# A change to a kernel

A Trainium2 kernel in raw Bass. Each change is traced through the code before it is run; then its result is given, and at the end why.

## The inputs

From the reference program:

~~~python
D_MODEL = 1024
BATCH = 1
SEQ = 512
DEPTH = 1
MEM_LEN = 256
MIX_WIDTH = D_MODEL
HGRN_WIDTH = MIX_WIDTH // 2
MLSTM_WIDTH = MIX_WIDTH - HGRN_WIDTH
HGRN_HEADS = 4
HGRN_HEAD_DIM = HGRN_WIDTH // HGRN_HEADS
MLSTM_HEADS = 4
MLSTM_HEAD_DIM = MLSTM_WIDTH // MLSTM_HEADS
CONV_WIDTH = 5
XATTN_HEADS = 4
XATTN_HEAD_DIM = D_MODEL // XATTN_HEADS
D_FF = 4 * D_MODEL
CHUNK = 64
NORM_EPS = 1e-6
MLSTM_FGATE_BIAS = 3.0
IN_SPLITS = (HGRN_WIDTH, HGRN_WIDTH, HGRN_WIDTH, HGRN_WIDTH, HGRN_WIDTH,
             MLSTM_WIDTH, MLSTM_WIDTH, MLSTM_WIDTH, MLSTM_WIDTH,
             MLSTM_HEADS, MLSTM_HEADS, MLSTM_HEADS, MLSTM_HEADS)
D_IN = 5 * HGRN_WIDTH + 4 * MLSTM_WIDTH + 4 * MLSTM_HEADS
ATT_HEADS = 8
ATT_KV_HEADS = 2
ATT_HEAD_DIM = 64
ATT_GROUP = ATT_HEADS // ATT_KV_HEADS
ATT_Q_DIM = ATT_HEADS * ATT_HEAD_DIM
ATT_KV_DIM = ATT_KV_HEADS * ATT_HEAD_DIM
WINDOW = 128
ATT_BLOCK = 128
ROPE_DIM = ATT_HEAD_DIM // 4
ROPE_THETA = 500000.0
GLA_HEADS = 4
EPS = 1e-6
def setup_inputs(seed=0):
    out = dict(first_inputs(seed))
    for name, value in second_inputs(seed + 1).items():
        if name != "x":
            out[name + "_2"] = value
    return out
def setup_inputs(seed=0):
    import zlib
    import numpy as np
    out = dict(_drawn_inputs(seed))
    spreads = {}
    factors = {'norm_xattn': 7.923,
     'norm_mem': 4.104,
     'mlstm_conv_b': 5.558,
     'attn_sink_2': 57.519,
     'norm_ple_2': 3.007}
    for name, (base, spread) in spreads.items():
        noise = np.random.default_rng([zlib.crc32(name.encode()), seed]).standard_normal(out[name].shape)
        drawn = base * np.exp(spread * noise) if base else spread * noise
        out[name] = __import__('jax').numpy.asarray(drawn.astype(out[name].dtype))
    for name, factor in factors.items():
        out[name] = (out[name] * factor).astype(out[name].dtype)
    return out
~~~

## The kernel

This version passes the check below. Parts that the changes do not touch are left out, as marked.

~~~python
from contextlib import ExitStack
from itertools import chain
import numpy as np
import concourse.bass as bass
from concourse import mybir
ALU = mybir.AluOpType
ACT = mybir.ActivationFunctionType
F32 = mybir.dt.float32
F32R = mybir.dt.float32r
I32 = mybir.dt.int32
AX = mybir.AxisListType
P = 128
S = 512
D = 1024
ST = S // P
KT = D // P
# ... lines 17 to 35 left out
STAGES = [("norm_mix", KT), ("proj_h", 20), ("gz", 1), ("hgrn", HG_OPS, LEFT), ("proj_m", 16, RIGHT),
# ... lines 37 to 42 left out
          ("proj_v", 8, RIGHT), ("alpha", 8, LEFT), ("gatt", 8, RIGHT), ("yatt", 8), ("gla", GLA_OPS, LEFT),
          ("proj_r", 8 + 8, RIGHT), ("turn_gla", KT, LEFT),
# ... lines 45 to 47 left out
COLUMNS = ((("norm_mix", "norm_mix", 0, 8), ("norm_xattn", "norm_xattn", 0, 8), ("norm_mem", "norm_mem", 0, 8), ("norm_mlp", "norm_mlp", 0, 8),
            ("norm_mix_2", "norm_mix_2", 0, 8), ("norm_ffn_2", "norm_ffn_2", 0, 8), ("norm_ple_2", "norm_ple_2", 0, 8),
            ("b_qf", "b_in", 0, 12), ("b_mqk", "b_in", 2560, 8), ("conv_w", "mlstm_conv_w", 0, 40), ("conv_b", "mlstm_conv_b", 0, 8)),
           (("mix_g", "hgrn_norm", 0, 4), ("mix_g2", "mlstm_norm", 0, 4), ("gla_g", "gla_norm_2", 0, 8),
            ("bias_f", "gla_gate_bias_fwd_2", 0, 4), ("bias_b", "gla_gate_bias_bwd_2", 0, 4)))
BASE, BANK, USE = {}, [], []
_uses = [0] * 8
for _name, _count, *_where in STAGES:
    BASE[_name] = len(BANK)
    _where = _where[0] if _where else tuple(range(8))
    for _i in range(_count):
        BANK.append(_where[_i % len(_where)])
        USE.append(_uses[BANK[-1]])
        _uses[BANK[-1]] += 1
def program(nc, A, out):
    ctx = ExitStack()
    with ctx:
        build(nc, ctx, A, out)
def build(nc, ctx, A, out):
    def sb(name, shape, dt=F32):
        return ctx.enter_context(nc.sbuf_tensor(name, shape, dt))
    x_keep = nc.dram_tensor("x_keep", (S, D), F32, kind="Internal").ap()
    p_keep = nc.dram_tensor("p_keep", (P, 8 * 512), F32, kind="Internal").ap()
    def sem(name):
        return ctx.enter_context(nc.semaphore(name))
    arena_at = -(-nc.sbuf_base // 32) * 32
    arena = sb("arena", [P, ARENA])
    arena_r = nc.alloc_sbuf_tensor_at("arena_r", [P, ARENA], F32R, offset=arena_at)
    X = sb("X", [P, ST, D])
    shared_at = -(-nc.sbuf_base // 32) * 32
    shared = sb("shared", [P, 4 * PANEL])
# ... lines 79 to 81 left out
    ident = sb("ident", [P, P])
    ones = sb("ones", [P, S])
    chunk_mask = sb("chunk_mask", [P, 4 * CW])
    levels_m = sb("levels_m", [P, 2, len(LEVELS), 64])
    tri = sb("tri", [P, 3, P])
# ... lines 87 to 92 stand in the diff
    class Area:
        def __init__(self, at=0, of=None):
            self.at, self.of = at, arena if of is None else of
        def take(self, *dims):
            n = int(np.prod(dims))
            a = self.of[:, self.at:self.at + n]
            self.at += n
            assert self.at <= ARENA, self.at
            if len(dims) == 1:
                return a
            names = "abcdef"[:len(dims)]
            return a.rearrange(f"p ({' '.join(names)}) -> p {' '.join(names)}", **dict(zip(names, dims)))
    bank_full = [sem(f"bank_full{i}") for i in range(8)]
    bank_free = [sem(f"bank_free{i}") for i in range(8)]
    panels_full = [sem(f"panels_full{i}") for i in range(RING // 2)]
    raw_full = [sem(f"raw_full{i}") for i in range(4)]
    stage_end = sem("stage_end")
    sems = {}
    def S_(name):
        if name not in sems:
            sems[name] = sem(name)
        return sems[name]
# ... lines 115 to 120 left out
    def bank_written(eng, n):
        eng.wait_ge(bank_full[BANK[n]], USE[n] + 1)
    def bank_take(eng, n):
        bank_written(eng, n)
# ... lines 125 to 127 left out
    def bank_done(eng, n):
        eng.wait_ge(bank_free[BANK[n]], USE[n] + 1)
    def release_own(eng, ins, n):
        bank_release(ins, n)
        bank_done(eng, n)
    class Chain:
        def __init__(self, eng, name):
            self.eng, self.sem, self.n = eng, sem(name), 0
        def __call__(self, ins):
            self.n += 1
            ins.then_inc(self.sem, 1)
            self.eng.wait_ge(self.sem, self.n)
            return ins
    met = []
    class Stages:
        def __init__(self, eng):
            self.eng, self.n = eng, 0
            met.append(self)
        def __call__(self):
            self.n += 1
            self.eng.drain().then_inc(stage_end, 1)
            self.eng.wait_ge(stage_end, 4 * self.n)
    panels, parts = [], []
    PB = {}
    own_signals = split_count = 0
    part_used = sem("part_used")
    def add(w, c0, n, base, groups=4, k0=0, kt=KT, closes=True, split=True):
        nonlocal own_signals, split_count
        count = min(4, kt)
        kp = kt // count
        first = len(parts)
        for q in range(count):
            last = closes and q == count - 1
            src = w[0, (k0 + q * kp) * P:(k0 + (q + 1) * kp) * P, c0:c0 + n].rearrange("(k p) n -> p k n", p=P)
# ... lines 162 to 165 left out
            parts.append(dict(src=src, kp=kp, n=n, k0=q * kp, split=split_count if split else 0,
                              bank=base + groups - 1 if last else None, signal=own_signals))
        panels.append(dict(parts=range(first, len(parts)), base=base, groups=groups, closes=closes))
    def stage(name, w, cols, base=None, **kw):
        PB[name] = len(panels)
        for i, c0 in enumerate(cols):
            add(w, c0, 512, (BASE[name] if base is None else base) + 4 * i, **kw)
    W1, W2 = A["w_in"], A["w_in_2"]
    stage("proj_h", W1, range(0, 2560, 512))
    stage("proj_m", W1, range(2560, 4608, 512))
    PB["xk"] = len(panels)
    for i in range(2):
        add(A["w_xkv"], 512 * i, 512, BASE["xk%d" % i])
    PB["xv"] = len(panels)
    for i in range(2):
        add(A["w_xkv"], D + 512 * i, 512, BASE["xv"] + 2 * i, groups=MT_)
    stage("out1", A["w_out"], (0, 512))
    stage("xqkv", A["w_xq"], (0, 512))
    stage("xout", A["w_xo"], (0, 512))
    for half in range(2):
        stage("up%d" % half, A["w_up"], range(2048 * half, 2048 * half + 2048, 512))
        PB["down%d" % half] = len(panels)
        for i in range(2):
            for k in range(2):
                add(A["w_down"], i * 512, 512, BASE["down%d" % half] + 4 * i, k0=(2 * half + k) * KT, closes=k == 1)
    PB["proj_a"] = len(panels)
    add(W2, 0, 512, BASE["proj_a"])
    add(W2, 512, 256, BASE["proj_a"] + 4)
    stage("proj_g", W2, (768, 1280))
    stage("proj_v", W2, (1792, 2304))
# ... lines 196 to 203 left out
    late = len(parts)
# ... lines 205 to 210 left out
    def part_done(eng, p):
        if parts[p]["bank"] is not None:
            bank_written(eng, parts[p]["bank"])
        else:
            eng.wait_ge(part_used, parts[p]["signal"])
# ... lines 216 to 220 left out
    COL = {}
    for which in range(2):
        at = 0
        for name, _, _, count in COLUMNS[which]:
# ... lines 225 to 227 left out
        which, c = COL[name]
# ... lines 229 to 232 left out
    sink = small[:, 96:104]
    pos_f = small[:, 104:108]
    sm_a, sm_b, sm_c, sm_d = (small[:, 112 + 16 * i:128 + 16 * i] for i in range(4))
    pos_i = small[:, 180:184].bitcast(I32)
    invf = small[:, 184:192]
# ... lines 238 to 259 left out
    WG = Area(vm_at).take(KT, P)
# ... lines 261 to 286 left out
    def first_act(act):
        act.wait_ge(S_("consts"), 1)
        act.activation(small[:, 19:20], eps_, ACT.Sqrt)
        for j in range(ST + 1):
            if j < ST:
                act.wait_ge(S_("x_in%d" % j), 16)
                act.activation(XS[:, j, :], X[:, j, :], ACT.Square, scale=1.0 / 32.0, accum_out=mean8[:, 0, 0, j:j + 1]).then_inc(S_("first_sq"), 1)
# ... lines 294 to 319 left out
    eight = lambda name: range(BASE[name], BASE[name] + 8)
    def fused_act(act, tag, added, gain, dst, base, whole=False):
# ... lines 322 to 330 left out
        for i in range(2):
            act.activation(half(XS, ST - 1, i), half(X, ST - 1, i), ACT.Copy, scale=inv[:, 0, ST - 1:ST]).then_inc(S_("fused_xa"), 1)
# ... lines 333 to 339 left out
    def fused_dve(dve, link, tag, added, gain, dst, base, whole=False):
# ... lines 341 to 366 left out
    def final_mix_act(act, added):
# ... lines 368 to 379 left out
        for i in range(2):
            act.activation(half(XS, ST - 1, i), half(XS, ST - 1, i), ACT.Copy, scale=inv[:, 1, ST - 1:ST]).then_inc(S_("fused_xa"), 1)
        for d in range(KT):
            evac_hi(act, BASE["norm_mix2"] + d, XTS[:, 0, d, :], par("norm_mix_2", d))
    def final_mix_dve(dve, link, added):
        dve.wait_ge(S_("nf_in"), 16)
        for i in range(2):
            for j in range(ST):
# ... lines 388 to 390 left out
                dve.tensor_tensor(half(XS, j, i), half(X, j, i), bc[:, i * 512:(i + 1) * 512], ALU.mult).then_inc(S_("xg"), 1)
# ... lines 392 to 413 left out
    class Hidden:
        def __init__(self, first):
            self.first = first
    def product(pe, w, x, fm, toks=S, cn=512, ready=None):
        for _ in product_steps(pe, w, x, fm, toks, cn, ready):
            pass
    def product_steps(pe, w, x, fm, toks=S, cn=512, ready=None):
        panel = panels[w]
        for p in panel["parts"]:
# ... lines 423 to 436 left out
            for g in range(panel["groups"]):
# ... lines 438 to 440 left out
                for kk in range(part["kp"]):
                    k = part["k0"] + kk
                    for a, b in pairs:
# ... lines 444 to 446 left out
                        else:
                            j, c0 = g % ST, g // ST * 512
# ... lines 449 to 461 left out
    def split_parts_of(pool, link, name, count=None, skip=0, takes_over=False):
        todo = [p for w in range(PB[name], next_stage(name)) for p in panels[w]["parts"] if parts[p]["split"]]
        if takes_over:
            pool.wait_ge(S_("w_split"), parts[todo[skip]]["split"] - 1)
        for p in todo[skip:None if count is None else skip + count]:
            pool.wait_ge(raw_full[p % 4], 16 * (p // 4 + 1))
            s_ = parts[p]["split"]
            if s_ > 2:
                part_done(pool, split_parts[s_ - 3])
            hi, lo = split_slot(p)
            link(pool.tensor_tensor(hi, raw(p), small[:, 18:19].to_broadcast([P, hi.shape[1]]), ALU.add))
            pool.tensor_tensor(lo, raw(p), hi.bitcast(F32), ALU.subtract).then_inc(S_("w_split"), 1)
            split_turn[0] += 1
# ... lines 475 to 500 left out
        for _ in range(count):
            next(steps, None)
    def gates_product(pe, w, bank, n, count):
        pe.wait_ge(S_("gates_split"), count)
# ... lines 505 to 509 left out
    def evac_hi(act, n, dst, gain=1.0, toks=S):
        bank = bank_take(act, n)
        act.activation(dst, bank[:, 0:toks], ACT.Copy, scale=gain).then_inc(S_("x_hi"), 1)
# ... lines 513 to 606 left out
    def hg_act(act):
        hi, done = [2], [0]
        def keys_of(m):
# ... lines 610 to 612 left out
            act.activation(HK, NLK[:, d, :, c * C:(c + 1) * C], ACT.Exp, scale=-1.0).then_inc(S_("h_k"), 1)
# ... lines 614 to 619 left out
        for m in range(2 * ST):
            d, i, c = chunk_of(m)
            cv = hg_view(CH, d, c)
            for l, b in enumerate(LEVELS):
# ... lines 624 to 628 left out
                act.activation(k, k, ACT.Exp, scale=-1.0 if d == 0 else 1.0).then_inc(S_("h_e"), 1)
# ... lines 630 to 781 left out
        for _ in steps:
# ... lines 783 to 832 left out
    def mix_turn(pe, n0, d0, count=4):
# ... lines 834 to 843 left out
    def conv_silu(act, part):
# ... lines 845 to 849 left out
        act.drain().then_inc(S_("conv"), 4)
    def conv_taps(dve, link, part):
# ... lines 852 to 858 left out
        dve.sem_inc(S_("conv_y"), 4)
# ... lines 860 to 865 left out
    def mix_act(act, link, hi):
# ... lines 867 to 870 left out
        act.dma_start(MEMX, A["mem"].rearrange("a (j p) d -> p (a j) d", p=P)).then_inc(S_("mem_in"), 16)
# ... lines 872 to 893 left out
        act.activation(RE[0:64, :], RE[0:64, :], ACT.Exp, scale=-1.0).then_inc(S_("rows"), 1)
# ... lines 895 to 897 left out
        act.drain().then_inc(S_("cols"), 1)
# ... lines 899 to 909 left out
        act.dma_start(X[:, :, :], A["x"].rearrange("a (j p) d -> p (a j) d", p=P)).then_inc(S_("x_again"), 16)
# ... lines 911 to 951 left out
    def mix_dve(dve, link):
# ... lines 953 to 961 left out
        dve.sem_inc(S_("r_a"), 1)
# ... lines 963 to 982 left out
        dve.sem_inc(S_("mt"), 1)
# ... lines 984 to 1007 left out
        for h in range(H):
# ... lines 1009 to 1012 left out
            for d in range(2):
                dve.sem_inc(bank_free[BANK[spread(h, d)]], 1)
# ... lines 1015 to 1056 left out
    ZW = Area(0).take(KT, P)
    ZWS = Area(KT * P, arena_r).take(2, KT, P)
    ZT = Area(3 * KT * P).take(S)
    UP = Area(3 * KT * P + S).take(S)
# ... lines 1061 to 1073 left out
    SCO = a.take(2, ST, 384)
    PRO = a.take(3, ST, 384)
# ... lines 1076 to 1084 stand in the diff
    cg_at = sco_at + KT * S
    a = Area(cg_at + 2 * H * ST * CW)
    MID, NMID, END = (a.take(2, H, ST) for _ in range(3))
    a = Area(gla_at)
    QE, KE, KF = (a.take(H, C) for _ in range(3))
    QF, AT_, KDT_ = ([a.take(H, C) for _ in range(2)] for _ in range(3))
    GST = a.take(H, 256)
    SQD = [a.take(256) for _ in range(2)] + [levels_m.rearrange("p d l x -> p (d l x)")[:, 256 * i:256 * i + 256] for i in range(2)]
    GR = [bc[:, :].rearrange("p (j x) -> p j x", j=ST), Area(ST * D).take(ST, 512)]
# ... lines 1094 to 1104 left out
    XG = [a.take(KT, P) for _ in range(2)]
    OH = [a.take(ST, 2, CAP) for _ in range(2)]
    AOH = [a.take(2, S) for _ in range(2)]
# ... lines 1108 to 1112 left out
    ring = [a.take(XPANEL) for _ in range(6)]
    ring += [shared[:, i * XPANEL:(i + 1) * XPANEL] for i in (2, 3, 0, 1, 4, 5, 6, 7)]
    assert len(ring) == RING
# ... lines 1116 to 1120 left out
    PS_ = [arena[:, hg_at + 512 * i:hg_at + 512 * i + 512] for i in range(6)] + [bc[:, 512 * i:512 * i + 512] for i in range(2)]
# ... lines 1122 to 1133 left out
    NH = 8
# ... lines 1135 to 1141 left out
    att_bank = {x: BASE["attn"] + i for i, x in enumerate(att_order)}
# ... lines 1143 to 1188 left out
    def attn_act(act):
        done, place = [0], {x: k for k, x in enumerate(att_order)}
        for h in range(NH + 2):
            if h < NH:
# ... lines 1193 to 1199 left out
                act.activation(att_cell(sm_d, h), att_cell(sm_b, h), ACT.Exp, bias=sink[:, h:h + 1]).then_inc(S_("aexp"), 1)
# ... lines 1201 to 1213 left out
    def attn_dve(dve, link):
        dve.memset(SCO[:, :, 0, 0:P], NEG)
        link(dve.memset(SCO[:, :, ST - 1, 2 * P:3 * P], NEG))
        for h in range(NH + 3):
# ... lines 1218 to 1223 left out
            if h < NH:
# ... lines 1225 to 1234 left out
                dve.tensor_scalar(att_cell(sm_b, h), att_cell(sm_a, h), sink[:, h:h + 1], -1.0, ALU.max, ALU.mult).then_inc(S_("amax"), 1)
# ... lines 1236 to 1304 left out
    def gla_act(act, link):
# ... lines 1306 to 1357 left out
        act.drain().then_inc(S_("gr"), 1)
# ... lines 1359 to 1444 left out
    def expert_load(sp, q):
        e, c, w, i = q % 2, q // 2 % 4, q // 8 % 3, q // 24
        src = A[("w_exp_gate_2", "w_exp_up_2", "w_exp_down_2")[w]][0, 2 * i + e, 2 * c * P:(2 * c + 2) * P, :]
        if q >= RING:
            sp.wait_ge(S_("x_used"), (q - RING) // 2 + 1)
        sp.dma_start(ring[q % RING].rearrange("p (k n) -> p k n", k=2), src.rearrange("(k p) n -> p k n", p=P)).then_inc(panels_full[q // 2 % (RING // 2)], 16)
    def expert_product(pe, name, w, i):
        banks_ = [bank_claim(pe, x_bank[name, i, h]) for h in range(2)]
        for c in range(4):
# ... lines 1454 to 1468 left out
            else:
                ins.then_inc(bank_full[BANK[x_bank[name, i, 1]]], 1)
                pe.drain().then_inc(S_("x_used"), 1)
# ... lines 1472 to 1515 left out
    def expert_act(act, i):
        for h in range(2):
# ... lines 1518 to 1521 left out
            act.sem_inc(bank_free[BANK[n]], 1)
# ... lines 1523 to 1530 left out
    def expert_choice(dve, i):
# ... lines 1532 to 1534 left out
        dve.tensor_tensor(OH[i % 2], iota[:, :].unsqueeze(1).unsqueeze(1).to_broadcast(cells),
                          SLOT[:, :, 2 * i:2 * i + 2].unsqueeze(3).to_broadcast(cells), ALU.is_equal).then_inc(S_("oh"), 1)
        dve.wait_ge(S_("oh"), i + 1)
        dve.tensor_tensor(AOH[i % 2][:, 0].rearrange("p (j e c) -> p j e c", j=ST, e=2), OH[i % 2],
                          AFF[:, :, 2 * i:2 * i + 2].unsqueeze(3).to_broadcast(cells), ALU.mult).then_inc(S_("aoh"), 1)
    def expert_gathered(dve, i):
        if i == PAIRS:
            return
        which, c0 = COL["norm_ffn_2"]
        for half in range(2):
            n = x_bank["x", i, half]
            bank = bank_take(dve, n)
            gain = PT[:, which, c0 + 4 * half:c0 + 4 * half + 4].unsqueeze(2).to_broadcast([P, 4, P])
# ... lines 1548 to 1551 left out
    def expert_dve(dve, i):
# ... lines 1553 to 1555 left out
        for h in range(2):
# ... lines 1557 to 1562 left out
            dve.sem_inc(bank_free[BANK[n]], 1)
# ... lines 1564 to 1569 left out
    def ple_evacuate(act, g):
        bank = bank_take(act, ple[g])
        bank_release(act.activation(PS_[g], bank[:, :], ACT.Copy), ple[g])
    @block.gpsimd
    def _(pool):
        meet = Stages(pool)
        link = Chain(pool, "pool_own")
        def early(name):
            split_parts_of(pool, link, name, count=2)
        def rest(name, skip=2):
            split_parts_of(pool, link, name, skip=skip)
        def split_gates(w, parts_):
            shape = list(parts_.shape)[2:]
            w = w.rearrange("p (j r) n -> p j (r n)", j=shape[0])
            link(pool.tensor_tensor(parts_[:, 0], w, small[:, 18:19].unsqueeze(2).to_broadcast([P] + shape), ALU.add))
            pool.tensor_tensor(parts_[:, 1], w, parts_[:, 0].bitcast(F32), ALU.subtract).then_inc(S_("gates_split"), 1)
        pool.memset(small[:, :], 0.0).then_inc(S_("zeroed"), 1)
        link(pool.memset(ident[:, :], 0.0))
# ... lines 1588 to 1604 stand in the diff
        pool.memset(tri[:, :, :], 1.0)
        link(pool.memset(band[:, :, :], 0.0))
        split_lo(pool, link, "proj_h", lo_at, 5)
        for i, (bs, st, cmul) in enumerate(((0, 1, -1), (-1, -1, 1), (0, -1, 1))):
# ... lines 1609 to 1617 left out
        for d in range(2):
            for l, b in enumerate(LEVELS):
# ... lines 1620 to 1622 left out
                link(pool.affine_select(out=m, in_=m, compare_op=ALU.is_ge, fill=0.0, base=-lo,
                                        pattern=[[-2 * b, 64 // b], [0, b]], channel_multiplier=1))
# ... lines 1625 to 1631 stand in the diff
        mix_pool(pool, link)
        rest("out1", 0)
        bank_written(pool, cell_out(H - 1, ST - 1))
# ... lines 1635 to 1667 stand in the diff
    @block.tensor
    def _(pe):
        meet = Stages(pe)
        first_pe(pe)
        for i in range(5):
            product(pe, PB["proj_h"] + i, XB, fm=i < 3, ready=eight("norm_mix") if i == 0 else None)
        n = BASE["gz"]
        gates_product(pe, WGS, bank_claim(pe, n), n, 1)
# ... lines 1676 to 1712 left out
        fused_pe(pe, "n5", BASE["norm_mix2"])
        turned_mix2 = range(BASE["norm_mix2"], BASE["norm_mix2"] + KT)
        product(pe, PB["proj_a"], XB, fm=False, ready=turned_mix2)
# ... lines 1716 to 1722 stand in the diff
        for i in range(6):
            n = BASE["turn_qk"] + i
            bank = bank_claim(pe, n)
            for j in range(ST):
                src = (AQ[:, j, 2 * i:2 * i + 2, :].rearrange("p h x -> p (h x)") if i < 4
# ... lines 1728 to 1736 stand in the diff
            r = slice(32 * (i // 4), 32 * (i // 4) + 16)
            bank = bank_claim(pe, n)
            bank_ready(pe.matmul(bank[:, :], UP[r, (i % 4) * P:(i % 4 + 1) * P], ZT[r, :], start=True, stop=True), n)
            run_steps(steps, 1)
        for _ in steps:
# ... lines 1742 to 1748 stand in the diff
        gla_turn(pe, 0)
        for _ in steps:
            pass
        gla_turn(pe, 1)
        for i in range(2):
            product(pe, PB["ygla"] + i, [GTS[:, b] for b in range(2)], fm=True, ready=eight("turn_gla"))
        product(pe, PB["out2"], XB, fm=False, ready=eight("ygla"))
# ... lines 1756 to 1799 left out
        fused_pe(pe, "n7", BASE["norm_ple"])
        for i in range(2):
            product(pe, PB["ple_gate"] + i, XB, fm=False, ready=eight("norm_ple"))
    @block.scalar
    def _(act):
        meet = Stages(act)
        link = Chain(act, "act_own")
# ... lines 1807 to 1812 stand in the diff
            bank_release(act.activation(QH[:, h, :], bank[:, :], ACT.Silu, bias=par("b_qf", h)), n)
        for d in range(2):
# ... lines 1815 to 1821 left out
            link(act.activation(t, t, ACT.Exp, scale=-1.0))
# ... lines 1823 to 1831 left out
        fused_act(act, "n2", eight("out1"), "norm_xattn", XTS, BASE["norm_x"])
# ... lines 1833 to 1836 left out
        def powers(h):
            for i in range(ST * h, ST * h + ST):
                n = BASE["xscore"] + i
                act.wait_ge(S_("xmax"), i + 1)
                bank_release(act.activation(XPA[:, i // ST, i % ST, :], banks[BANK[n]][:, 0:MEM], ACT.Exp, bias=sm_b[:, i:i + 1], scale=256 ** -0.5,
                                            accum_out=sm_c[:, i:i + 1]), n)
        def turned_powers(h):
            for k in range(MT_):
                n = BASE["xturn"] + 2 * h + k
                bank = bank_take(act, n)
                if h >= 2:
                    bank_written(act, BASE["xpv"] + 2 * (h - 2) + 1)
# ... lines 1849 to 1864 left out
        fused_act(act, "n4", eight("xout"), "norm_mlp", XTS, BASE["norm_mlp"])
        for half_ in range(2):
            for f in range(16):
                n = BASE["up%d" % half_] + f
                bank_done(act, n)
# ... lines 1870 to 1890 stand in the diff
                bank_done(act, BASE["alpha"] + 4 * d + i)
            if d:
                act.wait_ge(S_("gt_used"), 1)
            link(act.activation(GT, CG[:, d].rearrange("p h c x -> p (h c) x")[:, :, 1:CW], ACT.Abs))
            link(act.activation(GT, GT, ACT.Exp, scale=-1.0))
            act.activation(GT, GT, ACT.Ln, bias=1.0).then_inc(S_("ln_g"), 1)
        for i in range(8):
# ... lines 1898 to 1904 stand in the diff
        for i in range(8):
            n = BASE["ygla"] + i
            act.wait_ge(S_("y_sum"), i + 1)
            act.activation(XTS[:, 0, i, :], banks[BANK[n]][:, :], ACT.Copy).then_inc(S_("y_hi"), 1)
        act.dma_start(X[:, :, :], x_keep.rearrange("(j p) d -> p j d", p=P)).then_inc(S_("x_back"), 16)
        act.dma_start(PIN[:, :, :], A["p_2"][0].rearrange("a (j p) d -> p (a j) d", p=P)).then_inc(S_("p_in"), 16)
        act.dma_start(WP[:, :, :], A["w_ple_2"][0].rearrange("(k p) n -> p k n", p=P)).then_inc(S_("wp_in"), 16)
        act.dma_start(WR[:, :, :], A["w_router_2"][0].rearrange("(k p) n -> p k n", p=P)).then_inc(S_("wr_in"), 16)
        act.dma_start(bc[:, D:2 * D], A["norm_final_2"].partition_broadcast(P)).then_inc(S_("gain_in"), 16)
# ... lines 1914 to 1924 left out
        act.drain().then_inc(S_("p_out"), 1)
        act.wait_ge(S_("p_out"), 1)
        act.dma_start(p_keep[:, 0:6 * 512], arena[:, hg_at:hg_at + 6 * 512]).then_inc(S_("p_kept"), 16)
        act.dma_start(p_keep[:, 6 * 512:8 * 512], bc[:, 0:D]).then_inc(S_("p_kept"), 16)
# ... lines 1929 to 1932 left out
        for i in range(2):
# ... lines 1934 to 1939 left out
            for j in range(ST):
                act.wait_ge(S_("x_ple"), i * ST + j + 1)
                last = act.activation(SQF[:, i, j, :], half(X, j, i), ACT.Square, scale=1.0 / 32.0, accum_out=mean8[:, 0, i, j:j + 1])
# ... lines 1943 to 1945 left out
        act.wait_ge(S_("end_r"), 1)
        for j in range(2):
            act.activation(X[:, j, :], XS[:, j, :], ACT.Copy, scale=inv[:, 0, j:j + 1]).then_inc(S_("y_act"), 1)
    @block.vector
    def _(dve):
        meet = Stages(dve)
        link = Chain(dve, "dve_own")
        freq = (500000.0 ** (-np.arange(0, 16, 2, dtype=np.float32) / np.float32(16))).astype(np.float32)
        dve.wait_ge(S_("zeroed"), 1)
        dve.memset(eps_, EPS).then_inc(S_("consts"), 1)
# ... lines 1956 to 1961 stand in the diff
            bank_release(dve.tensor_scalar(CH[:, d, h, :, 1:CW], bank[:, :].rearrange("p (c x) -> p c x", x=C), par("b_qf", 4 + i), None, ALU.add), n)
        dve.wait_ge(S_("chunk_mask"), 1)
# ... lines 1964 to 1973 left out
        dve.sem_inc(S_("cum_h"), 1)
        dve.wait_ge(S_("bc_in"), 64)
        for j in range(ST):
            n = BASE["proj_h"] + 12 + j
            bank = bank_take(dve, n)
            bank_release(dve.tensor_tensor(VH[:, j, :], bank[:, :], bc[:, 0:512], ALU.add), n)
        for j in range(ST):
            n = BASE["proj_h"] + 16 + j
            bank = bank_take(dve, n)
            bank_release(dve.tensor_tensor(GATE[:, j, 0:512], bank[:, :], bc[:, 512:1024], ALU.add), n)
# ... lines 1984 to 1992 left out
        fused_dve(dve, link, "n2", eight("out1"), "norm_xattn", XTS, BASE["norm_x"])
        def shares(h):
# ... lines 1995 to 1997 left out
            dve.tensor_tensor(XPA[:, h], XPA[:, h], sm_d[:, c].unsqueeze(2).to_broadcast([P, ST, MEM]), ALU.mult).then_inc(S_("xprob"), 1)
# ... lines 1999 to 2009 left out
        fused_dve(dve, link, "n4", eight("xout"), "norm_mlp", XTS, BASE["norm_mlp"])
        for half_ in range(2):
# ... lines 2012 to 2025 left out
            if half_ == 0:
                add_dve(dve, eight("down0"))
        final_mix_dve(dve, link, BASE["down1"])
        for j in range(ST):
            n = BASE["proj_a"] + j
            bank = bank_take(dve, n)
            bank_release(dve.tensor_copy(AQ[:, j].rearrange("p h x -> p (h x)"), bank[:, :]), n)
        for j in range(ST):
# ... lines 2034 to 2059 stand in the diff
            dve.tensor_tensor(r[2], t2, cs, ALU.mult)
            link(dve.tensor_tensor(r[3], t1, sn, ALU.mult))
            dve.tensor_tensor(t1, r[0], r[1], ALU.subtract)
            link(dve.tensor_tensor(t2, r[2], r[3], ALU.add))
        ks = AKV[:, :, 0:128].rearrange("p j (g x) -> p j g x", g=2)
# ... lines 2065 to 2073 stand in the diff
            bank = bank_take(dve, n)
            bank_release(dve.tensor_scalar(CG[:, i // 4, i % 4, :, 1:CW], bank[:, :].rearrange("p (c x) -> p c x", x=C),
                                           par("bias_f" if i < 4 else "bias_b", i % 4), None, ALU.add), n)
        for d in range(2):
# ... lines 2078 to 2080 left out
            dve.sem_inc(S_("gt_used"), 1)
# ... lines 2082 to 2089 left out
        dve.tensor_tensor(OTS[:, 1], OT, OTS[:, 0].bitcast(F32), ALU.subtract).then_inc(S_("ots"), 1)
        for i in range(8):
            n = BASE["yatt"] + i
# ... lines 2093 to 2099 stand in the diff
            if i < 8:
                bank = bank_take(dve, BASE["ygla"] + i)
# ... lines 2102 to 2113 left out
        release_own(dve, dve.tensor_tensor(AFF[:, :, :], logits, sm_a[:, 0:ST].unsqueeze(2).to_broadcast([P, ST, NE]), ALU.subtract), n)
        dve.sem_inc(S_("rmax"), 1)
# ... lines 2116 to 2118 left out
        dve.tensor_tensor(AFF[:, :, :], AFF[:, :, :], sm_c[:, 0:ST].unsqueeze(2).to_broadcast([P, ST, NE]), ALU.mult).then_inc(S_("aff"), 1)
# ... lines 2120 to 2137 left out
        gain = bc[:, D:2 * D]
# ... lines 2139 to 2161 left out
    def _(sp):
        x = A["x"].rearrange("a (j p) d -> p (a j) d", p=P)
        for j in range(ST):
            sp.dma_start(X[:, j, :], x[:, j, :]).then_inc(S_("x_in%d" % j), 16)
        sp.dma_start(PT[:, :, :], A["columns"].rearrange("p (w n) -> p w n", w=2)).then_inc(S_("cols_in"), 16)
        def load(p):
            if p >= 4:
                if parts[p - 4]["split"]:
                    sp.wait_ge(S_("w_split"), parts[p - 4]["split"])
                else:
# ... lines 2172 to 2178 stand in the diff
            if q == 6:
                bank_written(sp, out2[7])
            if q == 8:
                bank_written(sp, BASE["router"])
            expert_load(sp, q)
        sp.wait_ge(S_("x_used"), x_panel(PAIRS - 1, 1, 3, 1) // 2 + 1)
        sp.dma_start(PP[:, :, :, :], p_keep.rearrange("p (i j d) -> p i j d", i=2, j=ST)).then_inc(S_("pp_in"), 16)
        for p in range(late, len(parts)):
            load(p)
        y = out.rearrange("a (j p) d -> p (a j) d", p=P)
        for n, name in ((1, "y_act"), (1, "y_dve"), (2, "y_act"), (2, "y_dve")):
            j = n - 1 if name == "y_act" else n + 1
            sp.wait_ge(S_(name), n)
            sp.dma_start(y[:, j, :], X[:, j, :]).then_inc(S_("stored"), 16)
        sp.wait_ge(S_("stored"), 16 * ST)
    assert len({m.n for m in met}) == 1, [m.n for m in met]
    assert split_turn[0] == split_count
_INS = ['x', 'mem', 'norm_mix', 'norm_xattn', 'norm_mem', 'norm_mlp', 'norm_final', 'w_in', 'b_in', 'hgrn_lb_logits',
        'hgrn_norm', 'mlstm_conv_w', 'mlstm_conv_b', 'mlstm_norm', 'w_out', 'w_xq', 'w_xkv', 'w_xo', 'w_up', 'w_down',
        'p_2', 'positions_2', 'norm_mix_2', 'w_in_2', 'gla_gate_up_fwd_2', 'gla_gate_bias_fwd_2',
        'gla_gate_up_bwd_2', 'gla_gate_bias_bwd_2', 'attn_sink_2', 'gla_norm_2', 'w_branch_attn_2',
        'w_branch_gla_2', 'w_out_2', 'norm_ffn_2', 'w_router_2', 'w_exp_gate_2', 'w_exp_up_2', 'w_exp_down_2',
        'norm_ple_2', 'w_ple_gate_2', 'w_ple_2', 'norm_final_2']
def kernel(**inputs):
    import numpy as _np
    import concourse.bacc as _bacc
    from concourse import mybir as _mybir
    from concourse.bass_utils import run_bass_kernel_spmd as _run
    nc = _bacc.Bacc("TRN2", target_bir_lowering=False, num_devices=1)
    arrays, args = {}, {}
    for name in _INS:
        a = _np.ascontiguousarray(inputs[name])
        arrays[f"in_{name}"] = a
        args[name] = nc.dram_tensor(f"in_{name}", a.shape, _mybir.dt.from_np(a.dtype), kind="ExternalInput").ap()
    cols = _np.zeros((P, 2, P), _np.float32)
    for which in range(2):
        at = 0
        for _, name, first, count in COLUMNS[which]:
            cols[:, which, at:at + count] = arrays[f"in_{name}"].reshape(-1)[first:first + count * P].reshape(count, P).T
# ... lines 2218 to 2223 stand in the diff
    program(nc, args, out)
    r = _run(nc, [arrays], core_ids=[0])
    return r.results[0]["out_0"]
~~~

## The check

Each version is built for the chip and then run in the instruction-level simulator with its race detector on. The run must end, and the outputs must be finite and agree with the reference within bounds. A version can fail by a data race, a semaphore race, a deadlock, NaN or inf, wrong values, a read of memory that it has not written, or a refusal by the build. The simulator fills memory that was never written with NaN and refuses most reads of bytes that still belong to an earlier tile.

## Change 1, to the kernel above

~~~diff
--- before.py
+++ after.py
@@ -87,6 +87,8 @@
     band = sb("band", [P, 3, P])
     iota = sb("iota", [P, CAP])
     PT = sb("PT", [P, 2, P])
+    rope = sb("rope", [P, 6, ST, 8])
+    CS_, SN_, ANG = rope[:, 0], rope[:, 1], rope[:, 2:6]
     bc = sb("bc", [P, 2048])
     small = sb("small", [P, 256])
     banks = [ctx.enter_context(nc.psum_tensor(f"bank{i}", [P, S], F32)) for i in range(8)]
@@ -1076,9 +1078,7 @@
     a = Area(sco_at)
     AQ = a.take(ST, 8, 64)
     KDUP = a.take(ST, 2, 2, 64)
-    CS_, SN_ = a.take(ST, 8), a.take(ST, 8)
     RT = a.take(4, ST, 8, 8)
-    ANG = a.take(4, ST, 8)
     OTS = Area(gla_at + 4 * S, arena_r).take(2, 4, S)
     MERGED = Area(sco_at).take(KT, S)
     CG = Area(sco_at + KT * S).take(2, H, ST, CW)
@@ -1588,17 +1588,10 @@
         pool.affine_select(out=ident[:, :], in_=ident[:, :], compare_op=ALU.not_equal, fill=1.0, base=0,
                            pattern=[[-1, P]], channel_multiplier=1).then_inc(S_("ident"), 1)
         early("proj_h")
-        for i, c0 in enumerate((1536, 2048, 3584, 4096)):
-            pool.dma_start(bc[:, i * 512:(i + 1) * 512], A["b_in"][0, c0:c0 + 512].partition_broadcast(P)).then_inc(S_("bc_in"), 16)
-        pool.dma_start(sink, A["attn_sink_2"][0].partition_broadcast(P)).then_inc(S_("sink_in"), 16)
-        pool.dma_start(pos_i, A["positions_2"].rearrange("a (j p) -> p (a j)", p=P), allow_slow_non_contiguous=True).then_inc(S_("sink_in"), 16)
         link(pool.memset(chunk_mask[:, :], 1.0))
         for d in range(2):
             pool.memset(CH[:, d, :, :, 0:1], 0.0)
         pool.memset(chunk_mask[:, :].rearrange("p (c x) -> p c x", c=4)[:, :, 0:1], 0.0).then_inc(S_("chunk_mask"), 1)
-        link(pool.memset(WG[:, :, :], 0.0))
-        for q in range(4):
-            pool.dma_start(WG[:, :, 32 * q:32 * q + 4], W1[0, :, 4608 + 4 * q:4612 + 4 * q].rearrange("(k p) n -> p k n", p=P)).then_inc(S_("wg_in"), 16)
         lo_at = [2]
         split_lo(pool, link, "proj_h", lo_at, 4)
         pool.memset(ones[:, :], 1.0)
@@ -1625,7 +1618,7 @@
                 pool.affine_select(out=m, in_=m, compare_op=ALU.is_ge, fill=0.0, base=hi,
                                    pattern=[[2 * b, 64 // b], [0, b]], channel_multiplier=-1)
         assert lo_at[0] == 20
-        pool.wait_ge(S_("wg_in"), 64)
+        pool.wait_ge(S_("wg_in"), 16)
         split_gates(WG, WGS)
         early("proj_m")
         hg_pool(pool, link)
@@ -1635,33 +1628,17 @@
         pool.dma_start(bc[:, 0:D], A["norm_final"].partition_broadcast(P)).then_inc(S_("nf_in"), 16)
         for name in ("xqkv", "xout", "up0", "down0", "up1", "down1"):
             rest(name, 0)
-        bank_written(pool, BASE["norm_mix2"] + KT - 1)
-        link(pool.memset(ZW[:, :, :], 0.0))
-        zc = W2[0, :, 3840:3872].rearrange("(k p) n -> p k n", p=P)
-        for i in range(2):
-            pool.dma_start(ZW[:, :, 32 * i:32 * i + 16], zc[:, :, 16 * i:16 * i + 16]).then_inc(S_("zw_in"), 16)
-        for i, nm in enumerate(("gla_gate_up_fwd_2", "gla_gate_up_bwd_2")):
-            pool.dma_start(UP[32 * i:32 * i + 16, :], A[nm][0]).then_inc(S_("up_in"), 16)
         rest("proj_a", 0)
-        pool.wait_ge(S_("zw_in"), 32)
+        pool.wait_ge(S_("zw_in"), 16)
         split_gates(ZW, ZWS)
-        early("proj_g")
-        meet()
-        split_parts_of(pool, link, "proj_g", skip=2, count=2)
-        pool.wait_ge(S_("up_in"), 32)
-        meet()
-        rest("proj_g", 4)
+        rest("proj_g", 0)
         rest("proj_v", 0)
-        early("gatt")
-        meet()
+        bank_written(pool, att_bank["turn", NH - 1, 2])
         for d in range(2):
             pool.memset(CG[:, d, :, :, 0:1], 0.0)
         pool.drain().then_inc(S_("cg_zero"), 1)
-        rest("gatt")
-        rest("yatt", 0)
-        early("proj_r")
-        meet()
-        rest("proj_r")
+        for name in ("gatt", "yatt", "proj_r"):
+            rest(name, 0)
         rest("ygla", 0)
         rest("out2", 0)
         rest("ple_gate", 0)
@@ -1716,7 +1693,6 @@
         product(pe, PB["proj_a"] + 1, XB, fm=False, cn=256, ready=turned_mix2)
         n = BASE["z"]
         gates_product(pe, ZWS, bank_claim(pe, n), n, 2)
-        meet()
         steps = chain(*(product_steps(pe, PB["proj_g"] + i, XB, fm=i < 2) for i in range(4)))
         run_steps(steps, rope_steps)
         pe.wait_ge(S_("roped"), 1)
@@ -1728,9 +1704,10 @@
                        else KDUP[:, j, i - 4].rearrange("p u x -> p (u x)"))
                 ins = pe.transpose(bank[:, j * P:(j + 1) * P], src, ident[:, :])
             bank_ready(ins, n)
-        meet()
+        for i in range(6):
+            bank_done(pe, BASE["turn_qk"] + i)
         attn_pe(pe, steps)
-        meet()
+        pe.wait_ge(S_("up_in"), 32)
         steps = chain(*(product_steps(pe, PB["gatt"] + i, XB, fm=True) for i in range(2)))
         for i in range(8):
             n = BASE["alpha"] + i
@@ -1742,7 +1719,6 @@
             pass
         pe.wait_ge(S_("ots"), 1)
         product(pe, PB["yatt"], [OTS[:, b] for b in range(2)], fm=True)
-        meet()
         steps = chain(*(product_steps(pe, PB["proj_r"] + i, XB, fm=i < 2) for i in range(4)))
         gla_pe(pe, steps)
         run_steps(steps, 8)
@@ -1807,6 +1783,9 @@
         first_act(act)
         hi = [2]
         split_hi(act, "proj_h", hi, 6)
+        act.wait_ge(S_("ang"), 1)
+        act.activation(SN_, ANG[:, 0], ACT.Sin)
+        act.activation(CS_, ANG[:, 0], ACT.Sin, scale=0.5).then_inc(S_("sin"), 1)
         for h in range(H):
             n = BASE["proj_h"] + h
             bank = bank_take(act, n)
@@ -1870,21 +1849,18 @@
                 link(act.activation(HR[:, f % 4, :], HR[:, f % 4, :], ACT.Square))
                 act.activation(HTS[:, 0, f, :], HR[:, f % 4, :], ACT.Copy).then_inc(S_("ht_hi"), 1)
         final_mix_act(act, BASE["down1"])
+        act.dma_start(ZW[:, :, :], A["z_weights"].rearrange("p (k n) -> p k n", k=KT)).then_inc(S_("zw_in"), 16)
+        for i, nm in enumerate(("gla_gate_up_fwd_2", "gla_gate_up_bwd_2")):
+            act.dma_start(UP[32 * i:32 * i + 16, :], A[nm][0]).then_inc(S_("up_in"), 16)
         act.wait_ge(S_("x_final"), 1)
         act.dma_start(x_keep.rearrange("(j p) d -> p j d", p=P), X[:, :, :]).then_inc(S_("x_kept"), 16)
         bank = bank_take(act, BASE["z"])
         bank_release(act.activation(ZT[0:48, :], bank[0:48, :], ACT.Copy), BASE["z"])
-        meet()
-        act.wait_ge(S_("ang"), 1)
-        act.activation(SN_[:, :, :], ANG[:, 0], ACT.Sin)
-        act.activation(CS_[:, :, :], ANG[:, 0], ACT.Sin, scale=0.5).then_inc(S_("sin"), 1)
         for i in range(6):
             n = BASE["turn_qk"] + i
             bank = bank_take(act, n)
             bank_release(act.activation(QT[:, i, :] if i < 4 else KTT[:, i - 4, :], bank[:, :], ACT.Copy), n)
-        meet()
         attn_act(act)
-        meet()
         act.activation(OTS[:, 0], OT, ACT.Copy).then_inc(S_("ot_hi"), 1)
         for d in range(2):
             for i in range(4):
@@ -1898,7 +1874,6 @@
             n = BASE["gatt"] + i
             bank = bank_take(act, n)
             bank_release(act.activation(MERGED[:, i, :], bank[:, :], ACT.Sigmoid), n)
-        meet()
         act.wait_ge(S_("x_kept"), 16)
         gla_act(act, link)
         act.activation(SGG, SGG, ACT.Sigmoid).then_inc(S_("sgg"), 1)
@@ -1956,6 +1931,22 @@
         for i in range(8):
             dve.memset(invf[:, i:i + 1], float(freq[i]))
         first_dve(dve, link)
+        dve.wait_ge(S_("sink_in"), 32)
+        link(dve.tensor_copy(pos_f, pos_i))
+        link(dve.tensor_tensor(ANG[:, 0], pos_f.unsqueeze(2).to_broadcast([P, ST, 8]), invf.unsqueeze(1).to_broadcast([P, ST, 8]), ALU.mult))
+        link(dve.tensor_scalar(ANG[:, 1], ANG[:, 0], float(1 / (2 * np.pi)), None, ALU.mult))
+        link(dve.tensor_copy(ANG[:, 2].bitcast(I32), ANG[:, 1]))
+        link(dve.tensor_copy(ANG[:, 1], ANG[:, 2].bitcast(I32)))
+        c1 = 6.28125
+        c2 = float(np.float32(np.round((2 * np.pi - c1) * 2 ** 21) / 2 ** 21))
+        c3 = float(2 * np.pi - c1 - c2)
+        for c in (c1, c2, c3):
+            link(dve.scalar_tensor_tensor(ANG[:, 0], ANG[:, 1], -c, ANG[:, 0], ALU.mult, ALU.add))
+        link(dve.tensor_scalar(ANG[:, 0], ANG[:, 0], 3.1415925, -3.1415925, ALU.min, ALU.max))
+        dve.sem_inc(S_("ang"), 1)
+        dve.wait_ge(S_("sin"), 1)
+        link(dve.tensor_tensor(CS_, CS_, CS_, ALU.mult))
+        link(dve.tensor_scalar(CS_, CS_, -2.0, 1.0, ALU.mult, ALU.add))
         for i in range(8):
             d, h, n = i // 4, i % 4, BASE["proj_h"] + 4 + i
             bank = bank_take(dve, n)
@@ -2034,26 +2025,10 @@
             n = BASE["proj_a"] + 4 + j
             bank = bank_take(dve, n)
             bank_release(dve.tensor_copy(AKV[:, j, :], bank[:, 0:256]), n)
-        meet()
-        link(dve.tensor_copy(pos_f, pos_i))
-        link(dve.tensor_tensor(ANG[:, 0], pos_f.unsqueeze(2).to_broadcast([P, ST, 8]), invf.unsqueeze(1).to_broadcast([P, ST, 8]), ALU.mult))
-        link(dve.tensor_scalar(ANG[:, 1], ANG[:, 0], float(1 / (2 * np.pi)), None, ALU.mult))
-        link(dve.tensor_copy(ANG[:, 2].bitcast(I32), ANG[:, 1]))
-        link(dve.tensor_copy(ANG[:, 1], ANG[:, 2].bitcast(I32)))
-        c1 = 6.28125
-        c2 = float(np.float32(np.round((2 * np.pi - c1) * 2 ** 21) / 2 ** 21))
-        c3 = float(2 * np.pi - c1 - c2)
-        for c in (c1, c2, c3):
-            link(dve.scalar_tensor_tensor(ANG[:, 0], ANG[:, 1], -c, ANG[:, 0], ALU.mult, ALU.add))
-        link(dve.tensor_scalar(ANG[:, 0], ANG[:, 0], 3.1415925, -3.1415925, ALU.min, ALU.max))
-        dve.sem_inc(S_("ang"), 1)
-        dve.wait_ge(S_("sin"), 1)
-        link(dve.tensor_tensor(CS_[:, :, :], CS_[:, :, :], CS_[:, :, :], ALU.mult))
-        link(dve.tensor_scalar(CS_[:, :, :], CS_[:, :, :], -2.0, 1.0, ALU.mult, ALU.add))
         for x, nh in ((AQ, 8), (AKV[:, :, 0:128].rearrange("p j (h x) -> p j h x", h=2), 2)):
             t1, t2 = x[:, :, :, 0:8], x[:, :, :, 8:16]
-            cs = CS_[:, :, :].unsqueeze(2).to_broadcast([P, ST, nh, 8])
-            sn = SN_[:, :, :].unsqueeze(2).to_broadcast([P, ST, nh, 8])
+            cs = CS_.unsqueeze(2).to_broadcast([P, ST, nh, 8])
+            sn = SN_.unsqueeze(2).to_broadcast([P, ST, nh, 8])
             r = [RT[:, i, :, 0:nh, :] for i in range(4)]
             dve.tensor_tensor(r[0], t1, cs, ALU.mult)
             dve.tensor_tensor(r[1], t2, sn, ALU.mult)
@@ -2065,9 +2040,8 @@
         for u in range(2):
             last = dve.tensor_copy(KDUP[:, :, :, u, :], ks)
         last.then_inc(S_("roped"), 1)
-        meet()
+        bank_written(dve, BASE["turn_qk"] + 5)
         attn_dve(dve, link)
-        meet()
         dve.wait_ge(S_("cg_zero"), 1)
         for i in range(8):
             n = BASE["alpha"] + i
@@ -2093,7 +2067,6 @@
             bank = bank_take(dve, n)
             bank_done(dve, BASE["gatt"] + i)
             bank_release(dve.tensor_tensor(MERGED[:, i, :], bank[:, :], MERGED[:, i, :], ALU.mult), n)
-        meet()
         gla_dve(dve, link)
         dve.wait_ge(S_("sgg"), 1)
         for i in range(9):
@@ -2172,7 +2145,14 @@
                     part_done(sp, p - 4)
             part = parts[p]
             sp.dma_start(raw(p).rearrange("p (k n) -> p k n", k=part["kp"]), part["src"]).then_inc(raw_full[p % 4], 16)
-        for p in range(late):
+        for p in range(4):
+            load(p)
+        for i, c0 in enumerate((1536, 2048, 3584, 4096)):
+            sp.dma_start(bc[:, i * 512:(i + 1) * 512], A["b_in"][0, c0:c0 + 512].partition_broadcast(P)).then_inc(S_("bc_in"), 16)
+        sp.dma_start(sink, A["attn_sink_2"][0].partition_broadcast(P)).then_inc(S_("sink_in"), 16)
+        sp.dma_start(pos_i, A["positions_2"].rearrange("a (j p) -> p (a j)", p=P), allow_slow_non_contiguous=True).then_inc(S_("sink_in"), 16)
+        sp.dma_start(WG[:, :, :], A["g_weights"].rearrange("p (k n) -> p k n", k=KT)).then_inc(S_("wg_in"), 16)
+        for p in range(4, late):
             load(p)
         bank_done(sp, BASE["ygla"] + 7)
         for q in range(2 * 4 * 3 * PAIRS):
@@ -2218,6 +2198,14 @@
             at += count
     for q in range(4):
         cols[32 * q:32 * q + 4, 1, P - 1] = arrays["in_b_in"][0, 4608 + 4 * q:4612 + 4 * q]
+    gw, zw = (_np.zeros((P, KT, P), _np.float32) for _ in range(2))
+    for q in range(4):
+        gw[:, :, 32 * q:32 * q + 4] = arrays["in_w_in"][0, :, 4608 + 4 * q:4612 + 4 * q].reshape(KT, P, 4).transpose(1, 0, 2)
+    for i in range(2):
+        zw[:, :, 32 * i:32 * i + 16] = arrays["in_w_in_2"][0, :, 3840 + 16 * i:3856 + 16 * i].reshape(KT, P, 16).transpose(1, 0, 2)
+    for name, a in (("g_weights", gw), ("z_weights", zw)):
+        arrays[f"in_{name}"] = a.reshape(P, KT * P)
+        args[name] = nc.dram_tensor(f"in_{name}", (P, KT * P), _mybir.dt.float32, kind="ExternalInput").ap()
     arrays["in_columns"] = cols.reshape(P, 2 * P)
     args["columns"] = nc.dram_tensor("in_columns", (P, 2 * P), _mybir.dt.float32, kind="ExternalInput").ap()
     out = nc.dram_tensor("out_0", (1, S, D), _mybir.dt.float32, kind="ExternalOutput").ap()
~~~

### Trace

1. The hunks, in order.
 - Allocation: new `rope` [P,6,ST,8] gives `CS_`, `SN_`, `ANG`; their old places after `KDUP` go, so `RT` moves 64 columns lower.
 - Pool start: the `bc`, `sink`, `pos_i` and `WG` DMAs and the `WG` memset go. `wg_in` is awaited at 16.
 - Pool middle: the `ZW` memset and the `ZW` and `UP` DMAs go. `zw_in` is awaited at 16, four `meet()` go, and a `bank_written` on `att_bank["turn", NH - 1, 2]` precedes the `CG` memset.
 - PE: four `meet()` go; six `bank_done` on `turn_qk` and a wait `up_in` 32 come.
 - ACT: the two `Sin` move to after `split_hi`; `ZW` and `UP` DMAs come; four `meet()` go.
 - DVE: the angle work moves to after `first_dve`; `bank_written(turn_qk+5)` comes; four `meet()` go.
 - SP: four loads, then `bc` ×4, `sink`, `pos_i`, `WG`, then loads from 4.
 - Host: `g_weights` and `z_weights` are built.

2. `rope`: 6·4·8 = 192 floats, 768 bytes per partition, while the arena offsets shrink. `ANG = rope[:, 2:6]` is [P,4,ST,8], and `ANG[:, 0]` is [P,4,8], the shape of `SN_`. `ANG[:, 2].bitcast(I32)` is 4-byte on both sides. The first write of `ANG[:, 0]` is the DVE multiply, before the `Sin`; `ANG[:, 1]` and `ANG[:, 2]` are each written by a linked instruction before being read. The names hold.

3. `meet()` counts. The end asserts one `m.n` over the engines in `met`. Removed on Pool: after `early("proj_g")`, after the `up_in` wait, after `early("gatt")`, after `early("proj_r")`, so 4. PE: after `z`, `turn_qk`, `attn_pe`, `yatt`, so 4. ACT and DVE: 4 each. The counts stay equal and `assert` has no new cause to fire.

4. Weight contents. The old Pool code zeroed `WG` and then laid 4 columns at 32q. The host now fills `gw[:, :, 32q:32q+4]` from `reshape(KT, P, 4).transpose(1, 0, 2)`, which is "(k p) n -> p k n". At q=3 the source columns are 4620:4624 and the destination 96:100. `zw` does the same with 16 columns at 32i, source 3840 and 3856. One whole-tile DMA writes all 1024 columns, so no byte is left unwritten, and 16 is the full count for one DMA. Values agree.

5. Is there a cycle around `ang` and `sin`? ACT runs `first_act`, `split_hi` and then waits `ang` 1. DVE finishes `first_dve`, then waits `sink_in` 32. SP issues `sink` and `pos_i` after loads 0..3, and `load(p)` waits only under `if p >= 4`. So `sink_in` reaches 32 with no engine's help, DVE increments `ang`, ACT gives `sin`, DVE proceeds. The inside of `split_hi` is left out; its parts come from SP loads that follow these DMAs, none of which waits on ACT. No cycle is printed.

6. Which ordering left with the moved DMAs? Pool begins with `pool.memset(small[:, :], 0.0).then_inc(S_("zeroed"), 1)`. It covers all 256 columns of `small`. Aliases inside it: `sink = small[:, 96:104]` and `pos_i = small[:, 180:184].bitcast(I32)`. Before the change Pool itself issued both DMAs, behind that memset in its own program, with linked instructions (each followed by a wait) in between.

7. Now SP issues them. SP's program from the start: four `sp.dma_start(X[:, j, :], ...)` with no wait; `PT` with no wait; `load(0)` to `load(3)`, where the `p >= 4` branch is skipped, so each is only `sp.dma_start(raw(p)..., part["src"])`; four `bc` DMAs with no wait; then `sp.dma_start(sink, ...)` and `sp.dma_start(pos_i, ...)`. No `wait_ge(S_("zeroed"), 1)` occurs, nor any wait at all. Does an indirect path exist? Any path from the Pool memset to the SP DMA must end in a wait on SP, and there is none before these two. The Trainium skill's overview says that engines have separate instruction streams and synchronize only through semaphores. So two writes to `small[:, 96:104]` and to `small[:, 180:184]` are unordered.

8. Does the later reader order them? DVE waits `zeroed` before `memset(eps_)` and `sink_in` 32 before `tensor_copy(pos_f, pos_i)`. That makes both writes precede the read but puts neither write before the other; if the memset landed last, the sinks and positions would be zero. In practice the memset is likely early, which leaves the values right in time, but nothing orders the pair.

9. `bc` and `WG` from SP. Does another engine write them earlier? `bc` has no printed earlier writer; its first reader waits `bc_in` 64, four DMAs at 16. `WG` sits in the arena at `vm_at`, its memset is gone, and the next printed user, `split_gates(WG, WGS)`, waits 16. These two close on the printed lines.

10. `ZW` and `UP` from ACT. The old guard was `bank_written(pool, BASE["norm_mix2"] + KT - 1)`. ACT now issues after `final_mix_act`, whose `for d in range(KT)` calls `evac_hi`, and its `bank_take` waits the same banks, d=7 included. `UP` is read by the PE alpha matmuls behind `up_in` 32, two DMAs at 16. The guard is kept in another form.

11. Removed meets around attention. DVE's `SCO` memsets follow `bank_written(dve, BASE["turn_qk"] + 5)`, so all transposes reading `AQ` and `KDUP` are done. The `CG` memset on Pool waits for the last head's turn bank. PE waits six `turn_qk` releases before `attn_pe`, so `QT` and `KTT` are written. The overlaps behind these with `gla_at` and `sco_at` stay undecided.

12. Weighing. Step 7 is present on every schedule, at the very start of the program, and a race detector needs only the missing order, not a bad timing. Nothing else found precedes it. The forecast is a data race on `small` between the Pool memset and the SP DMAs of `sink` and `pos_i`.

Verdict before the run: it fails with a data race (chance of passing: 5 in 100).

### Result

The version failed with a data race.

~~~text
RaceCondition: Single-core race (core 0)
WRITE(small) without proper synchronization with prior op WRITE(small) which is Pool instruction #5, but this WRITE is only synchronized with Pool instructions through #4. The current op is SDMA packets on HWDGE queue of SP (qSPDynamicHW) engines 0,1,2,3,4,5,6,7,8,9,10,11,12,13,14,15 (#13 on engine 0).
Prior Instruction I-54 :  PL Memset out=[dt.float32@small_set:[[256, 128], [1, 256]]] mode=Const constant=0  update:S[zeroed]++1
Current Instruction I-14674 :  SP DMACopy out=[dt.float32@small_set+96:[[256, 128], [1, 8]]] in=[dt.float32@in_attn_sink_2_set:[[0, 128], [1, 8]]] queue=qSPDynamicHW mode=Copy oob_is_err=True cce_op=AluOpType.bypass single_packet=False ant_dge_precooked=True  update:S[sink_in]+=16
~~~

## Trying a fix

Step 7 found this: Pool instruction #5 is the `zeroed` memset, and the current write is SP's `sink` DMA at `small_set+96`. The repair must order `sink` and `pos_i` after that memset; one SP wait before both does so. `bc` and `WG` lie outside `small`.

~~~diff
--- before.py
+++ after.py
@@ -2150,4 +2150,5 @@
         for i, c0 in enumerate((1536, 2048, 3584, 4096)):
             sp.dma_start(bc[:, i * 512:(i + 1) * 512], A["b_in"][0, c0:c0 + 512].partition_broadcast(P)).then_inc(S_("bc_in"), 16)
+        sp.wait_ge(S_("zeroed"), 1)
         sp.dma_start(sink, A["attn_sink_2"][0].partition_broadcast(P)).then_inc(S_("sink_in"), 16)
         sp.dma_start(pos_i, A["positions_2"].rearrange("a (j p) -> p (a j)", p=P), allow_slow_non_contiguous=True).then_inc(S_("sink_in"), 16)
~~~

The memset's own increment brings `zeroed` to 1, so both later DMAs into `small` are ordered behind it. Pool reaches that memset before any wait, so SP cannot deadlock there, and no count changes. The main risk is a second race where the removed `meet()` calls guarded arena overlaps whose offsets are left out, likely around attention or the start of `gla_act`. Chance of passing: 62 in 100.

The patched version failed with a data race.

~~~text
RaceCondition: Single-core race (core 0)
READ(arena) without proper synchronization with prior op WRITE(arena) which is DVE instruction #683, but this READ is only synchronized with DVE instructions through #678.
Prior Instruction I-13646 : DVE TensorCopy wait:S[bank_full0]>=52 out=[dt.float32@arena_set+18432:[[26960, 128], [1, 512]]] in=[dt.float32@bank0_set:[[512, 128], [1, 512]]]  update:S[bank_free0]++1
Current Instruction I-13661 : DVE TensorTensor out=[dt.float32@arena_set+21504:[[26960, 128], [1, 256]]] in=[dt.float32@arena_set+18432:[[26960, 128], [64, 32], [1, 8]], dt.float32@rope_set:[[192, 128], [8, 4], [0, 8], [1, 8]]] op=AluOpType.mult 
~~~

### A second try, on top of the first

The race on `small` is gone and a second one shows. DVE #683 copies bank 0 to `arena_set+18432`, which is `AQ`; the current `TensorTensor` writes `RT[:, 0]` at 21504, 2048 + 1024 past `AQ`, and reads `AQ`, while DVE is synchronized only through #678. The change removed the `meet()` between the `proj_a` copies and the rope, and the linked angle work that followed it. `bank_release` signals but does not wait. A linked drain covers `AQ` and `AKV` together. The `meet()` before the `OTS[:, 0]` copy of `OT` left likewise: ACT now waits its own drain and a DVE drain there. `gla_act` lost its meeting after `yatt`, whose product reads `OTS`; since `gla_act` likely writes over that area, ACT waits the last `yatt` bank.

~~~diff
--- before.py
+++ after.py
@@ -1862,4 +1862,6 @@
             bank_release(act.activation(QT[:, i, :] if i < 4 else KTT[:, i - 4, :], bank[:, :], ACT.Copy), n)
         attn_act(act)
+        link(act.drain())
+        act.wait_ge(S_("att_dve"), 1)
         act.activation(OTS[:, 0], OT, ACT.Copy).then_inc(S_("ot_hi"), 1)
         for d in range(2):
@@ -1876,4 +1878,5 @@
             bank_release(act.activation(MERGED[:, i, :], bank[:, :], ACT.Sigmoid), n)
         act.wait_ge(S_("x_kept"), 16)
+        bank_written(act, BASE["yatt"] + 7)
         gla_act(act, link)
         act.activation(SGG, SGG, ACT.Sigmoid).then_inc(S_("sgg"), 1)
@@ -2026,4 +2029,5 @@
             bank = bank_take(dve, n)
             bank_release(dve.tensor_copy(AKV[:, j, :], bank[:, 0:256]), n)
+        link(dve.drain())
         for x, nh in ((AQ, 8), (AKV[:, :, 0:128].rearrange("p j (h x) -> p j h x", h=2), 2)):
             t1, t2 = x[:, :, :, 0:8], x[:, :, :, 8:16]
@@ -2043,4 +2047,5 @@
         bank_written(dve, BASE["turn_qk"] + 5)
         attn_dve(dve, link)
+        dve.drain().then_inc(S_("att_dve"), 1)
         dve.wait_ge(S_("cg_zero"), 1)
         for i in range(8):
~~~

The DVE drain and its wait finish every `AQ` and `AKV` copy before the rope reads them. The new ACT waits name work that stood before the removed `meet()` calls, so a cycle is unlikely, and one more semaphore is spent. The drains count alike in their chains. A further race remains quite possible where other removed meetings covered arena overlaps with left-out offsets, in attention or in the gla stage. Chance of passing: 58 in 100.

The patched version passed the check.

The passing run confirms the `zeroed` wait and the order of the `proj_a` copies before the rope; the patched version was not run on a chip. It cures both reported races, with `link(dve.drain())` ordering the `proj_a` copies. The `att_dve` wait, ACT's drain and the `yatt` wait guess at left-out lines. No run tested them alone, so they may be surplus order that gives up some overlap the change opened.

## Why change 1 failed

Two writes to the same bytes from two engines need a semaphore path between them. That rule decides the first race; the Trainium skill's overview says engines synchronise only through semaphores and calls unsynced concurrent access a real hazard. In the passing kernel Pool issued both DMAs after its memset, with waits from `link(...)` on later Pool instructions in between. The repair waits on the memset's own increment. A chip could zero the sinks or positions if the memset landed last; SP's earlier DMAs make that unlikely, and it was not run.

The second race falls under another rule: an instruction that reads what its own engine wrote needs a wait or an explicit drain as well. The Trainium skill's VectorE page says that the pipeline flush does not make such a read safe, and that a semaphore does. The same page measured stale values for consecutive instructions and none with one DVE op between; other copies lie between DVE #683 and this read, so a chip may well have read `AQ` right, though nothing waited for it. Before the change `meet()` gave that wait to `AQ`, and each `link(...)` of the angle work after it waited on a later DVE instruction.

The trace in hindsight. The forecast was right. Steps 6 and 7 decided it, and they hold. The counts recheck: four `meet()` removed per engine, 192 floats or 768 bytes for `rope`, source columns 4620:4624 at q=3.

Step 11 treats the removed meetings around attention as guards between engines. Neither it nor another step asks about the meeting before the rope, where DVE reads `AQ` that it has just copied. The second run stopped on that race, and it needed only printed lines.

Step 5's account of `split_hi`, "its parts come from SP loads that follow these DMAs", is a guess, since that body is left out; if `hi = [2]` is its first part, parts 2 and 3 come from `load(2)` and `load(3)`, which precede these DMAs. Step 9 also rests on printed lines only. The patched version passes, but with added waits after attention and before `gla_act`, so the overlaps that step 11 leaves undecided are not settled for the change as it stood.

To carry over. When a DMA moves from one engine's queue to another, check what the old engine's program order and waits protected, and whether the new queue waits on every earlier access that conflicts with it on the same bytes, including a write to the whole containing tensor such as an initial memset. When a meeting of several engines is removed, check too whether an engine behind it reads what that engine itself wrote before it.
